# A change to a kernel

A Trainium2 kernel in raw Bass. Each change is traced through the code before it is run; then its result is given, and at the end why.

## The inputs

From the reference program:

~~~python
D_MODEL = 1024
BATCH = 1
SEQ = 1024
DEPTH = 2
GRID_W = 64
CTX_LEN = 256
EPS = 1e-6
NEG_INF = -1e30
HEAD_DIM = 64
N_Q_HEADS = (D_MODEL // 2) // HEAD_DIM
N_KV_HEADS = N_Q_HEADS // 4
Q_GROUP = N_Q_HEADS // N_KV_HEADS
WINDOW = 128
BLOCK = 128
ROPE_BASE = 10000.0
ATT_WIDTH = N_Q_HEADS * HEAD_DIM
KV_WIDTH = N_KV_HEADS * HEAD_DIM
GM_WIDTH = D_MODEL // 2
GM_GROUPS = 8
GM_GROUP_DIM = GM_WIDTH // GM_GROUPS
CHUNK = 128
Q_END = ATT_WIDTH
KV_END = Q_END + 2 * KV_WIDTH
IN_WIDTH = KV_END + 2 * GM_WIDTH
MIX_WIDTH = ATT_WIDTH + GM_WIDTH
POOL_SIZES = (2, 4, 8, 16)
POOL_GROUPS = len(POOL_SIZES)
POOL_GROUP_DIM = D_MODEL // POOL_GROUPS
D_FF_DENSE = 256 * ((8 * D_MODEL // 3 + 255) // 256)
N_EXPERTS = 8
TOP_K = 2
D_FF_EXPERT = 7 * D_MODEL // 2
N_EVEN = (DEPTH + 1) // 2
N_ODD = DEPTH // 2
kernel_name = "hybrid_window_gmlp_pool_moe_dit"
_drawn_inputs = setup_inputs
def setup_inputs(seed: int = 0) -> dict:
    key = jax.random.key(seed)
    ks = jax.random.split(key, 24)
    D = D_MODEL
    f32 = jnp.float32
    nrm = lambda k, shp, s: jax.random.normal(k, shp, f32) * s
    return {
        "x": nrm(ks[0], (BATCH, SEQ, D), 1.0),
        "c": nrm(ks[1], (BATCH, D), 1.0),
        "ctx": nrm(ks[2], (BATCH, CTX_LEN, D), 1.0),
        "c_ctx": nrm(ks[3], (D,), 1.0),
        "w_ada": nrm(ks[4], (DEPTH, D, 6 * D), D ** -0.5),
        "b_ada": nrm(ks[5], (DEPTH, 6 * D), 0.02),
        "w_in": nrm(ks[6], (N_EVEN, D, IN_WIDTH), D ** -0.5),
        "attn_sink": nrm(ks[7], (N_EVEN, N_Q_HEADS), 1.0),
        "gm_gain": 1.0 + nrm(ks[8], (N_EVEN, GM_WIDTH), 0.1),
        "gm_w_s": nrm(ks[9], (N_EVEN, GM_GROUPS, CHUNK, CHUNK), CHUNK ** -0.5),
        "gm_b_s": 1.0 + nrm(ks[10], (N_EVEN, GM_GROUPS, CHUNK), 0.1),
        "w_out": nrm(ks[11], (N_EVEN, MIX_WIDTH, D), MIX_WIDTH ** -0.5),
        "ffn_w_gate": nrm(ks[12], (N_EVEN, D, D_FF_DENSE), D ** -0.5),
        "ffn_w_up": nrm(ks[13], (N_EVEN, D, D_FF_DENSE), D ** -0.5),
        "ffn_w_down": nrm(ks[14], (N_EVEN, D_FF_DENSE, D), D_FF_DENSE ** -0.5),
        "pool_w": nrm(ks[15], (N_ODD, POOL_GROUPS, POOL_GROUP_DIM, POOL_GROUP_DIM), POOL_GROUP_DIM ** -0.5),
        "pool_scale": 1.0 + nrm(ks[16], (N_ODD, D), 0.1),
        "router_w": nrm(ks[17], (N_ODD, D, N_EXPERTS), D ** -0.5),
        "moe_w_gate": nrm(ks[18], (N_ODD, N_EXPERTS, D, D_FF_EXPERT), D ** -0.5),
        "moe_w_up": nrm(ks[19], (N_ODD, N_EXPERTS, D, D_FF_EXPERT), D ** -0.5),
        "moe_w_down": nrm(ks[20], (N_ODD, N_EXPERTS, D_FF_EXPERT, D), D_FF_EXPERT ** -0.5),
        "final_gain": 1.0 + nrm(ks[21], (D,), 0.1),
    }
def setup_inputs(seed=0):
    import zlib
    import numpy as np
    out = dict(_drawn_inputs(seed))
    spreads = {}
    factors = {'attn_sink': 31.127}
    for name, (base, spread) in spreads.items():
        noise = np.random.default_rng([zlib.crc32(name.encode()), seed]).standard_normal(out[name].shape)
        drawn = base * np.exp(spread * noise) if base else spread * noise
        out[name] = __import__('jax').numpy.asarray(drawn.astype(out[name].dtype))
    for name, factor in factors.items():
        out[name] = (out[name] * factor).astype(out[name].dtype)
    return out
~~~

## The kernel

This version passes the check below. Parts that the changes do not touch are left out, as marked.

~~~python
from contextlib import ExitStack
import numpy as np
import concourse.bass as bass
from concourse import mybir
P = 128
D = 1024
SEQ = 1024
CTX_LEN = 256
DEPTH = 2
GRID_W = 64
EPS = 1e-6
NEG_INF = -1e30
HEAD = 64
Q_HEADS = D // 2 // HEAD
KV_WIDTH = Q_HEADS // 4 * HEAD
Q_END = Q_HEADS * HEAD
KV_END = Q_END + 2 * KV_WIDTH
GM_GROUPS = 8
# ... lines 19 to 21 left out
FF_DENSE = 2816
FF_EXPERT = 3584
# ... lines 24 to 29 stand in the diff
CHUNK_FF = 256
FB = CHUNK_FF // P
TOKENS = 512
TILES_PASS = TOKENS // P
EARLY_TILES = 3
ROUND = 16
# ... lines 36 to 59 left out
    out["band"] = np.stack([full[:, tile[i], tile[i]] for i in (0, 1, TX - 1)], 1)
# ... lines 61 to 75 left out
    def sem(name):
        used.append(nc.alloc_semaphore(f"{phase}_{name}"))
        return used[-1]
    ctx.callback(clear)
    return sem
def modulation_phase(nc, mod, dram, keep, first_load):
    F, R = mybir.dt.float32, mybir.dt.float32r
    ACT, ALU = mybir.ActivationFunctionType, mybir.AluOpType
    ctx = ExitStack()
    with ctx:
        def sb(n, s, d=F):
            return ctx.enter_context(nc.sbuf_tensor(f"mod_{n}", s, d))
        def ps(n, s):
            bank = ctx.enter_context(nc.psum_tensor(f"mod_{n}_ps", [P, 512], F))
            if len(s) == 3:
                return bank[:, 0:s[1] * s[2]].rearrange("p (a b) -> p a b", a=s[1])
            return bank[:, 0:s[1]]
        sem = phase_semaphores(nc, ctx, "mod")
# ... lines 94 to 98 left out
        c_silu = keep["c_silu"]
# ... lines 100 to 108 left out
        col_ps = [ps(f"col{i}", [P, 4, 2]) for i in range(2)]
        turn_ps = [ps(f"turn{i}", [P, TOKENS]) for i in range(3)]
# ... lines 111 to 178 left out
        def _(act):
# ... lines 180 to 193 left out
            for first, tiles, col in GROUPS:
                w = tiles * P
                for k in range(KD):
# ... lines 197 to 199 left out
                    act.activation(x_full[:, i % 2, 0:w], turn_ps[i % 3][:, 0:w], ACT.Identity,
                                   scale=keep["attn_cols"][:, col, k:k + 1], bias=keep["attn_cols"][:, col + 1, k:k + 1])\
# ... lines 202 to 207 left out
        def _(dve):
# ... lines 209 to 218 left out
            def columns_of(n):
                dve.wait_ge(col_mm, n + 1)
                vec, half = n // 2, (n % 2) * 4
# ... lines 222 to 244 left out
            for first, tiles, _ in GROUPS:
                for k in range(KD):
                    dve.wait_ge(rounded, i + 1)
                    here = slice(first * P, (first + tiles) * P)
# ... lines 249 to 255 stand in the diff
    with ctx:
        def sb(n, s, d=F):
            return ctx.enter_context(nc.sbuf_tensor(f"proj_{n}", s, d))
        def ps(n, s):
            bank = ctx.enter_context(nc.psum_tensor(f"proj_{n}_ps", [P, 512], F))
            if len(s) == 3:
                return bank[:, 0:s[1] * s[2]].rearrange("p (a b) -> p a b", a=s[1])
            return bank[:, 0:s[1]]
        sem = phase_semaphores(nc, ctx, "proj")
        W = 256
# ... lines 266 to 274 left out
        roped = [sb(f"roped{i}", [P, 2 * W], R) for i in range(2)]
# ... lines 276 to 291 stand in the diff
            rows = w_in.rearrange("a (k p) f -> p (a k) f", p=P)
            for i, piece in enumerate(PIECES):
                if i >= 2:
                    sp.wait_ge(mm, last_unit[i - 2] + 1)
                to, done = raw[i % 2], raw_ld[i % 2]
                at = {"q0": 0, "q1": W, "kv": Q_END, "u0": KV_END, "u1": KV_END + W, "v0": KV_END + 2 * W,
                      "v1": KV_END + 3 * W}[piece]
                if i > 0:
                    sp.dma_start(to[:, :, :], rows[:, :, at:at + W]).then_inc(done, 16)
                if i == 0:
                    sp.dma_start(cos[:, :, :], dram["cos"].rearrange("(t p) f -> p t f", p=P)).then_inc(tab_ld, 16)
                    sp.dma_start(sin[:, :, :], dram["sin"].rearrange("(t p) f -> p t f", p=P)).then_inc(tab_ld, 16)
# ... lines 304 to 306 left out
        def _(pe):
            def turn(u):
                if who[u] == "act":
                    return
                i = turns.index(u)
# ... lines 312 to 314 left out
                for j in range(4):
# ... lines 316 to 321 stand in the diff
                    pe.wait_ge(left[who[u - 4]], nth[u - 4])
                bank = out_ps[u % 4]
                here = slice(t * P, (t + 1) * P)
                for k in range(KD):
                    wh, wl = w_hi[i % 2][:, k, :], w_lo[i % 2][:, k, :]
                    pe.matmul(bank[:, :], keep["x_hi"][:, k, here], wh, start=(k == 0), stop=False)
                    pe.matmul(bank[:, :], keep["x_hi"][:, k, here], wl, start=False, stop=False)
                    last = pe.matmul(bank[:, :], keep["x_lo"][:, k, here], wh, start=False, stop=(k == KD - 1))
# ... lines 330 to 335 stand in the diff
            def round_piece(i):
# ... lines 337 to 342 left out
                act.activation(w_hi[i % 2][:, :, :], raw[i % 2][:, :, :], ACT.Copy).then_inc(rounded, 1)
            def copy_turned(u):
# ... lines 345 to 350 stand in the diff
                else:
                    act.activation(keep["k_parts"][:, :, t * P:(t + 1) * P], turn_ps[i % 2][:, :, :], ACT.Copy)\
                       .then_inc(turned_out, 1)
# ... lines 354 to 360 stand in the diff
                if who[u] == "act":
                    act.wait_ge(mm, u + 1)
                    half = int(PIECES[i][1])
                    to = (keep["u"] if PIECES[i][0] == "u" else keep["v_gm"])[:, t, half * W:(half + 1) * W]
                    act.activation(to, out_ps[u % 4][:, :], ACT.Gelu_apprx_tanh).then_inc(left["act"], 1)
                    if PIECES[i][0] == "v":
                        act.wait_ge(left["act"], nth[u])
                        if gelus:
                            act.wait_ge(squared, gelus)
                        gelus += 1
                        act.activation(square[:, :], to, ACT.Square, accum_out=keep["v_sums"][:, t, half:half + 1])\
                           .then_inc(squared, 1)
        @block.vector
        def _(dve):
            chain_n = [0]
            def link(ins):
# ... lines 377 to 383 left out
            def rotate(u, t, heads):
# ... lines 385 to 389 left out
                halves = "p (h a s f) -> p h a s f"
                for s in range(2):
                    o = with_sin[:, 0:n].rearrange(halves, h=heads, a=2, s=2)[:, :, :, s, :]
                    x = bank[:, 0:n].rearrange(halves, h=heads, a=2, s=2)[:, :, :, 1 - s, :]
                    y = sin[:, t:t + 1, :].rearrange("p o (a s f) -> p o a s f", a=2, s=2)[:, :, :, s, :]
                    last = dve.tensor_tensor(o, x, y.to_broadcast([P, heads, 2, HEAD // 4]), ALU.mult)
                link(last)
# ... lines 397 to 410 stand in the diff
                if n >= 2:
                    dve.wait_ge(turned, n - 1)
                if PIECES[i] != "kv":
# ... lines 414 to 430 left out
                    last = dve.tensor_tensor(parts[:, :, 1, d, :], whole, parts[:, :, 0, d, :].bitcast(F), ALU.subtract)
# ... lines 432 to 437 stand in the diff
    ACT, ALU, AX = mybir.ActivationFunctionType, mybir.AluOpType, mybir.AxisListType
    ctx = ExitStack()
    with ctx:
        def sb(n, s, d=F):
            return ctx.enter_context(nc.sbuf_tensor(f"att_{n}", s, d))
        def ps(n, s):
            return ctx.enter_context(nc.psum_tensor(f"att_{n}_ps", s, F))
        sem = phase_semaphores(nc, ctx, "att")
        CTX = TC * P
        GROUP = Q_HEADS // (KV_WIDTH // HEAD)
        KEYS = 3 * P + CTX
        mask_r = sb("mask_r", [P, 3 * P], R)
        ident_r = sb("ident_r", [P, P], R)
        w_mod = [sb(f"w_mod{i}", [P, KD // 2, D]) for i in range(2)]
        w_mod_ld, summed = [sem(f"w_mod_ld{i}") for i in range(2)], sem("summed")
# ... lines 453 to 455 left out
        sink_exp, sums, total, inverse = ([sb(f"{n}{i}", [P, 1]) for i in range(3)] for n in ("sink_exp", "sums", "total", "inverse"))
        PROBS = 4
        prob = [sb(f"prob{i}", [P, KEYS]) for i in range(PROBS)]
        prob_t = [sb(f"prob_t{i}", [P, 3 + TC, GROUP, P]) for i in range(2)]
        NEAR = 512
        FAR = NEAR - CTX
        score_ps = [ps(f"score{i}", [P, 1024]) for i in range(2)]
        turn_ps = ps("turn", [P, 1024])
        out_ps = [ps(f"out{i}", [P, 512]) for i in range(2)]
        ld, made, scored, chain, minus_ok, exp_ok = (sem(n) for n in ("ld", "made", "scored", "chain", "minus", "exp"))
# ... lines 466 to 471 stand in the diff
        block = ctx.enter_context(nc.Block())
        @block.sync
        def _(sp):
# ... lines 475 to 487 stand in the diff
            def score(s):
                n, h = STEPS[s]
                first, last, at = band(n)
                side = h // GROUP
                near, far = score_ps[s % 2][:, NEAR:NEAR + last - first], score_ps[s % 2][:, FAR:NEAR]
                if s == 0:
                    pe.wait_ge(made, 2)
                if s >= 2:
                    pe.wait_ge(exp_ok, s - 1)
                q = keep["q_parts"][:, h, n * P:(n + 1) * P]
                for part in range(2):
# ... lines 499 to 505 stand in the diff
                pe.wait_ge(scaled, s + 1)
                if s:
                    pe.wait_ge(copied, s)
                for j in range((last - first + CTX) // P):
                    x = pe.transpose(turn_ps[:, FAR + j * P:FAR + (j + 1) * P], prob[s % PROBS][:, j * P:(j + 1) * P],
                                     keep["ident"][:, :])
                x.then_inc(turned, 1)
            def value(g, quarter):
# ... lines 514 to 516 left out
                cols = slice(side * HEAD, (side + 1) * HEAD)
# ... lines 518 to 523 left out
                for odd, m in parts[quarter * len(parts) // 4:(quarter + 1) * len(parts) // 4]:
                    at, tile = tiles[m]
# ... lines 526 to 530 left out
            S = len(STEPS)
# ... lines 532 to 539 left out
        def _(dve):
# ... lines 541 to 545 left out
            def maxima(s):
                n, h = STEPS[s]
                first, last, _ = band(n)
                dve.wait_ge(scored, s + 1)
                link(dve.reduce_max(top[:, h:h + 1], score_ps[s % 2][:, FAR:NEAR + last - first], AX.X))
                dve.tensor_scalar(minus[n % 2][:, h:h + 1], top[:, h:h + 1], sinks[:, h:h + 1], -1.0, ALU.max, ALU.mult)\
                   .then_inc(minus_ok, 1)
            def inverse_of(s):
                b = s % 3
# ... lines 555 to 560 stand in the diff
                dve.tensor_copy(keep["att"][:, h // 2:(h + GROUP) // 2, n * P:(n + 1) * P],
                                out_ps[g % 2][:, 0:GROUP // 2 * P].rearrange("p (a q) -> p a q", q=P)).then_inc(written, 1)
            def add_modulation(m):
                i, k = divmod(m, KD)
                to, c = keep["mod_sum"][:, i, :], keep["c_silu"][:, 0, k:k + 1]
                j = m // (KD // 2)
                w = w_mod[j % 2][:, m % (KD // 2), :]
                dve.wait_ge(w_mod_ld[j % 2], 16 * (j // 2 + 1))
                if k == 0:
                    dve.tensor_scalar(to, w, c, None, ALU.mult).then_inc(summed, 1)
                else:
                    dve.wait_ge(summed, m)
# ... lines 573 to 588 stand in the diff
        def _(act):
            act.wait_ge(ld, 32)
            act.activation(ident_r[:, :], keep["ident"][:, :], ACT.Copy).then_inc(made, 1)
            act.activation(mask_r[:, :], prob[0][:, 0:3 * P], ACT.Copy).then_inc(made, 1)
            def exps(s):
                n, h = STEPS[s]
                first, last, _ = band(n)
                b, less, keys = s % 3, minus[n % 2][:, h:h + 1], last - first + CTX
                act.wait_ge(minus_ok, s + 1)
                if s >= PROBS:
                    act.wait_ge(turned, s - PROBS + 1)
# ... lines 600 to 613 stand in the diff
                g, h, keys = s // GROUP, s % GROUP, last - first + CTX
                act.wait_ge(turned, s + 1)
                if g >= 2:
                    act.wait_ge(valued, g - 1)
                act.activation(prob_t[g % 2][:, 0:keys // P, h, :],
                               turn_ps[:, FAR:FAR + keys].rearrange("p (a q) -> p a q", q=P), ACT.Copy).then_inc(copied, 1)
            S = len(STEPS)
            for s in range(S + 4):
                if s >= 4:
# ... lines 623 to 630 stand in the diff
    ctx = ExitStack()
    with ctx:
        def sb(n, s, d=F):
            return ctx.enter_context(nc.sbuf_tensor(f"mix_{n}", s, d))
        def ps(n, s):
            bank = ctx.enter_context(nc.psum_tensor(f"mix_{n}_ps", [P, 512], F))
            if len(s) == 3:
                return bank[:, 0:s[1] * s[2]].rearrange("p (a b) -> p a b", a=s[1])
# ... lines 639 to 654 stand in the diff
        gain = sb("gain", [P, GM])
# ... lines 656 to 662 left out
        ssum, sroot, srstd = (sb(n, [P, TX]) for n in ("ssum", "sroot", "srstd"))
# ... lines 664 to 670 stand in the diff
            sem(n) for n in ("made", "vec_mm", "vec_ok", "col_mm", "gate_mm", "gate_ok", "mod_st"))
        w_turned, w_copied, summed, rooted, rstd_ok, v_ok, mixed, gm_ok = (
            sem(n) for n in ("w_turned", "w_copied", "summed", "rooted", "rstd_ok", "v_ok", "mixed", "gm_ok"))
# ... lines 674 to 684 left out
        def _(sp):
            sp.dma_start(w_s[:, :, :], gm["w_s"].rearrange("a g t s -> t (a g) s")).then_inc(w_s_ld, 16)
            sp.dma_start(gain[:, :], gm["gain"][0, :].partition_broadcast(P)).then_inc(gain_ld, 16)
            blocks = gm["w_out"].rearrange("a (k p) f -> p (a k) f", p=P)
            for b in range(BLOCKS):
                k = slice(b * KB, (b + 1) * KB)
                sp.dma_start(w_raw[:, k, :], blocks[:, k, :]).then_inc(w_ld[b], 16)
# ... lines 692 to 700 stand in the diff
                    sp.wait_ge(x_st[t % 2], stores(t - 2))
# ... lines 702 to 718 stand in the diff
                if t >= TILES_PASS:
                    pool.dma_start(dram["xn"][t * P:(t + 1) * P, :], x_norm[t]).then_inc(x_st[t % 2], 16)
            for i in range(2):
# ... lines 722 to 739 stand in the diff
                if g >= 2:
# ... lines 741 to 752 stand in the diff
                    pe.wait_ge(gm_ok, GM_GROUPS)
                if t >= 2:
                    pe.wait_ge(cat_split, 2 * (t - 1))
                for j in range(4):
                    x = pe.transpose(turn_ps[t % 2][:, j, :], keep["u"][:, t, j * P:(j + 1) * P], keep["ident"][:, :])
                x.then_inc(turned, 1)
            def project(t):
# ... lines 760 to 765 left out
                for half in range(2):
                    bank = y_ps[2 * (t % 2) + half]
                    cols = slice(half * 512, (half + 1) * 512)
# ... lines 769 to 779 left out
        def _(act):
# ... lines 781 to 787 left out
            for i in range(2):
                act.wait_ge(w_turned, i + 1)
                act.activation(w_s_t[:, 4 * i:4 * i + 4, :], turn_ps[i][:, :, :], ACT.Copy).then_inc(w_copied, 1)
            for b in range(1, BLOCKS):
                round_w(b)
            def round_cat(t):
                for half in range(2):
# ... lines 795 to 798 left out
                    act.activation(cat_hi[t % 2][:, 4 * half:4 * half + 4, :], by_feature(t, half), ACT.Copy)\
                       .then_inc(cat_rounded, 1)
# ... lines 801 to 807 stand in the diff
                act.wait_ge(squared, t + 1)
                act.activation(sroot[:, t:t + 1], ssum[:, t:t + 1], ACT.Sqrt, scale=1.0 / D, bias=eps[:, 0:1]).then_inc(s_root, 1)
                act.wait_ge(s_rstd, t + 1)
                act.activation(x_norm[t], x_new[t % 2][:, :], ACT.Copy, scale=srstd[:, t:t + 1]).then_inc(x_normed, 1)
# ... lines 812 to 817 left out
        def _(dve):
            dve.memset(eps[:, :], EPS).then_inc(summed, 1)
            dve.tensor_tensor(v_sum[:, :], keep["v_sums"][:, :, 0], keep["v_sums"][:, :, 1], ALU.add).then_inc(summed, 1)
# ... lines 821 to 824 left out
            def scale_v(t):
                dve.scalar_tensor_tensor(keep["v_gm"][:, t, :], keep["v_gm"][:, t, :], rstd[:, t:t + 1], gain[:, :],
                                         ALU.mult, ALU.mult).then_inc(v_ok, 1)
            def rest_w(b):
# ... lines 829 to 838 stand in the diff
                dve.scalar_tensor_tensor(keep["u"][:, :, cols], gm_ps[g % 2][:, :, :], bias[:, g:g + 1], keep["u"][:, :, cols],
                                         ALU.add, ALU.mult).then_inc(gm_ok, 1)
# ... lines 841 to 860 left out
                scale_v(t)
# ... lines 862 to 871 stand in the diff
            rest_cat(0)
            dve.wait_ge(col_mm, 1)
            for i, (layer, vector) in enumerate(REST_VECTORS):
# ... lines 875 to 881 stand in the diff
                dve.tensor_copy(keep["gate0"][:, half * 512:(half + 1) * 512], gate_ps[half][:, :]).then_inc(gate_ok, 1)
# ... lines 883 to 887 left out
def pool_phase(nc, pool_scale, ident, dram, keep):
    F, R = mybir.dt.float32, mybir.dt.float32r
    ACT, ALU = mybir.ActivationFunctionType, mybir.AluOpType
    ctx = ExitStack()
    with ctx:
        def sb(n, s, d=F):
            return ctx.enter_context(nc.sbuf_tensor(f"pool_{n}", s, d))
        def ps(n, s):
            bank = ctx.enter_context(nc.psum_tensor(f"pool_{n}_ps", [P, 512], F))
            if len(s) == 3:
                return bank[:, 0:s[1] * s[2]].rearrange("p (a b) -> p a b", a=s[1])
            return bank[:, 0:s[1]]
        sem = phase_semaphores(nc, ctx, "pool")
        LEAD = 5
        G = len(POOL_SIZES)
        GD = D // G
        band, edge, weights, x_norm = (keep[n] for n in ("pool_band", "pool_edge", "pool_weights", "xn_rows"))
        shift, scale, gate, scales = (sb(n, [P, D]) for n in ("shift", "scale", "gate", "scales"))
# ... lines 906 to 910 left out
        scaled = sb("scaled", [P, D])
# ... lines 912 to 918 left out
        turn_ps = [ps(f"turn{i}", [P, 4, P]) for i in range(2)]
        y_ps = [ps(f"y{i}", [P, 512]) for i in range(4)]
# ... lines 921 to 1018 left out
            def copy_turned(t):
                for half in range(2):
                    act.wait_ge(turned, 2 * t + half + 1)
                    if t >= 2:
                        act.wait_ge(y_mm, t - 1)
                    act.activation(diff_t[t % 2][:, 4 * half:4 * half + 4, :], turn_ps[half][:, :, :], ACT.Copy)\
                       .then_inc(turned_out, 1)
# ... lines 1026 to 1104 left out
    F, I = mybir.dt.float32, mybir.dt.int32
# ... lines 1106 to 1108 left out
        def sb(n, s, d=F):
            return ctx.enter_context(nc.sbuf_tensor(f"route_{n}", s, d))
        def ps(n, s):
            bank = ctx.enter_context(nc.psum_tensor(f"route_{n}_ps", [P, 512], F))
            if len(s) == 3:
                return bank[:, 0:s[1] * s[2]].rearrange("p (a b) -> p a b", a=s[1])
            return bank[:, 0:s[1]]
        sem = phase_semaphores(nc, ctx, "route")
        E = N_EXPERTS
        router = sb("router", [P, KD, E])
        before = sb("before", [P, P])
# ... lines 1120 to 1144 left out
        started, ended, here, part, counts = (sb(n, [P, M, E]) for n in ("started", "ended", "here", "part", "counts"))
        count, above, table_f = sb("count", [P, M]), sb("above", [P, M, len(WIDTHS)]), sb("table_f", [P, 2, M])
        width_of = sb("width_of", [P, len(WIDTHS)])
        half_of, halves = sb("half_of", [P, TOKENS // ROUND]), sb("halves", [P, E, TOKENS // ROUND])
# ... lines 1149 to 1157 left out
        turn_ps = [ps(f"turn{i}", [P, TOKENS]) for i in range(3)]
# ... lines 1159 to 1163 left out
        ld, turned, h_ok, logit_mm, chain, exp_ok, either_ok, ranked, placed, listed = (
            sem(n) for n in ("ld", "turned", "h_ok", "logit_mm", "chain", "exp_ok", "either_ok", "ranked",
                             "placed", "listed"))
# ... lines 1167 to 1328 left out
    F, I = mybir.dt.float32, mybir.dt.int32
# ... lines 1330 to 1332 left out
        def sb(n, s, d=F):
            return ctx.enter_context(nc.sbuf_tensor(f"out_{n}", s, d))
        sem = phase_semaphores(nc, ctx, "out")
# ... lines 1336 to 1344 left out
        stored, summed, written = sem("stored"), sem("summed"), sem("written")
# ... lines 1346 to 1394 left out
def expert_mlp_phase(nc, name, shape, weights, columns, ident, rows_of, y_rows, table, aside=None, gate_row=None, results=None, y_out=None, last_stored=None, x_rows=None):
    F, R = mybir.dt.float32, mybir.dt.float32r
# ... lines 1397 to 1401 left out
        def sb(n, s, d=F):
            return ctx.enter_context(nc.sbuf_tensor(f"{name}_{n}", s, d))
        def ps(n):
            return ctx.enter_context(nc.psum_tensor(f"{name}_{n}", [P, TOKENS], F))
# ... lines 1406 to 1408 left out
        sem = phase_semaphores(nc, ctx, name)
# ... lines 1410 to 1427 left out
        y_ps = [ps(f"y{i}") for i in range(4)]
# ... lines 1429 to 1437 left out
        halves_added, y_whole = sem("halves"), sem("y_wh")
# ... lines 1439 to 2039 left out
def backbone(nc, a, tables, out):
    F, R, I = mybir.dt.float32, mybir.dt.float32r, mybir.dt.int32
    dram = dict(tables)
    for name, shape, dtype in (("pool_mod", [4, D], F), ("x2", [SEQ, D], F), ("x3", [SEQ + TOKENS, D], F),
                               ("xn", [SEQ + TOKENS, D], F)):
        dram[name] = nc.dram_tensor(f"scratch_{name}", shape, dtype).ap()
    outer = ExitStack()
    with outer:
        outer.enter_context(nc.allow_non_contiguous_dma(reason="small vectors and tables, one number to a partition"))
        def sb(stack, n, s, d=F):
            return stack.enter_context(nc.sbuf_tensor(n, s, d))
        keep = {
            "ident": sb(outer, "ident", [P, P]),
            "ffn_cols": sb(outer, "ffn_cols", [P, 3, KD]),
            "moe_cols": sb(outer, "moe_cols", [P, 3, KD]),
            "weight": sb(outer, "weight", [P, TOP_K, TX]),
            "token_of": sb(outer, "token_of", [P, LISTED_TILES], I),
# ... lines 2057 to 2067 left out
        with left:
            keep["attn_cols"] = left.enter_context(nc.sbuf_tensor("attn_cols", [P, 4, KD], F))
            keep["c_silu"] = left.enter_context(nc.sbuf_tensor("c_silu", [P, 2, KD], F))
            with right:
                with tokens_side:
                    for name in ("x_hi", "x_lo"):
                        keep[name] = tokens_side.enter_context(nc.sbuf_tensor(name, [P, KD, SEQ + CTX_LEN], R))
                    keep["w_first_raw"] = nc.alloc_sbuf_tensor_at("w_first_raw", [P, KD, CHUNK_FF], F, offset=nc.sbuf_base)
                    keep["w_first_lo"] = tokens_side.enter_context(nc.sbuf_tensor("w_first_lo", [P, KD, CHUNK_FF], R))
                    keep["first_ld"] = outer.enter_context(nc.semaphore("first_ld"))
                    def first_load(sp):
# ... lines 2079 to 2095 stand in the diff
                                                        "w_out": a["w_out"]}, dram, keep)
        def tile_rows(y):
            return lambda p, t: y[bass.ds((p * TILES_PASS + t) * P, P), :]
        def token_tile(pool, p, t, to):
# ... lines 2100 to 2130 left out
        class results:
# ... lines 2132 to 2134 left out
            def name_rows(pool, p):
                here = bass.ds(p * TILES_PASS, TILES_PASS)
# ... lines 2137 to 2168 left out
        return nc.dram_tensor(name, a.shape, mybir.dt.from_np(a.dtype), kind="ExternalInput").ap()
# ... lines 2170 to 2177 left out
~~~

## The check

Each version is built for the chip and then run in the instruction-level simulator with its race detector on. The run must end, and the outputs must be finite and agree with the reference within bounds. A version can fail by a data race, a semaphore race, a deadlock, NaN or inf, wrong values, a read of memory that it has not written, or a refusal by the build. The simulator fills memory that was never written with NaN and refuses most reads of bytes that still belong to an earlier tile.

## Change 1, to the kernel above

~~~diff
--- before.py
+++ after.py
@@ -24,6 +24,8 @@
 N_EXPERTS = 8
 TOP_K = 2
 REST_VECTORS = [(0, v) for v in range(2, 6)] + [(1, v) for v in range(6)]
+PROJ_VECTORS = 5
+VEC_ROWS = 2 * len(REST_VECTORS)
 KD = D // P
 TX = SEQ // P
 TC = CTX_LEN // P
@@ -249,7 +251,7 @@
                     dve.tensor_tensor(keep["x_lo"][:, k, here], x_full[:, i % 2, 0:tiles * P],
                                       keep["x_hi"][:, k, here].bitcast(F), ALU.subtract).then_inc(split, 1)
                     i += 1
-def projection_phase(nc, w_in, dram, keep):
+def projection_phase(nc, w_in, w_ada, dram, keep):
     F, R = mybir.dt.float32, mybir.dt.float32r
     ACT, ALU = mybir.ActivationFunctionType, mybir.AluOpType
     ctx = ExitStack()
@@ -276,16 +278,27 @@
         square = sb("square", [P, W])
         out_ps = [ps(f"out{i}", [P, W]) for i in range(4)]
         turn_ps = [ps(f"turn{i}", [P, 4, P]) for i in range(2)]
+        vec_ps = ps("vec", [P, 512])
+        w_mod = [nc.alloc_sbuf_tensor_at(f"proj_w_mod{i}", [P, KD // 2, D], F, offset=keep["q_parts_at"] + i * (KD // 2) * D * 4)
+                 for i in range(2)]
+        mod_acc = [nc.alloc_sbuf_tensor_at(f"proj_mod_acc{i}", [P, D], F, offset=keep["k_parts_at"] + i * D * 4) for i in range(2)]
+        w_mod_ld = [sem(f"w_mod_ld{i}") for i in range(2)]
+        summed, pick_ok, vec_mm, vec_out = (sem(n) for n in ("summed", "pick_ok", "vec_mm", "vec_out"))
         tab_ld, raw_ld = sem("tab_ld"), [sem(f"raw_ld{i}") for i in range(2)]
         rounded, split, mm, turned, turned_out, ready, chain, squared = (
             sem(n) for n in ("rounded", "split", "mm", "turned", "turned_out", "ready", "chain", "squared"))
         left = {"dve": sem("left_dve"), "act": sem("left_act")}
-        PIECES = ["u0", "q0", "q1", "kv", "u1", "v0", "v1"]
+        PIECES = ["u0", "u1", "v0", "v1", "q0", "q1", "kv"]
         UNITS = [(i, t) for i, piece in enumerate(PIECES) for t in range(TX + TC if piece == "kv" else TX)]
         who = ["act" if PIECES[i][0] in "uv" else "dve" for i, _ in UNITS]
         nth = [who[:u + 1].count(who[u]) for u in range(len(UNITS))]
         turns = [u for u, w in enumerate(who) if w == "dve"]
         last_unit = [max(u for u, (j, _) in enumerate(UNITS) if j == i) for i in range(len(PIECES))]
+        MOD_PIECES = 4
+        SUMS = PROJ_VECTORS * KD
+        MOD_LOADS = 2 * PROJ_VECTORS
+        reduced_at = [10 + 7 * i for i in range(PROJ_VECTORS)]
+        ROUND_AT, REST_AT = 3, 4
         block = ctx.enter_context(nc.Block())
         @block.sync
         def _(sp):
@@ -316,6 +329,16 @@
                     last = pe.transpose(turn_ps[i % 2][:, j, :], roped[i % 2][:, j * P:(j + 1) * P].bitcast(F),
                                         keep["ident"][:, :])
                 last.then_inc(turned, 1)
+            def reduce(v):
+                if v == 0:
+                    pe.wait_ge(pick_ok, 2)
+                pe.wait_ge(summed, (v + 1) * KD)
+                for half in range(2):
+                    row = 2 * v + half
+                    last = pe.matmul(vec_ps[0:VEC_ROWS, :], keep["pick"][:, VEC_ROWS - 1 - row:2 * VEC_ROWS - 1 - row],
+                                     mod_acc[v % 2][:, half * 512:(half + 1) * 512], start=(row == 0),
+                                     stop=(row == 2 * PROJ_VECTORS - 1))
+                last.then_inc(vec_mm, 1)
             for u, (i, t) in enumerate(UNITS):
                 pe.wait_ge(split, i + 1)
                 if u >= 4:
@@ -330,6 +353,8 @@
                 last.then_inc(mm, 1)
                 if u >= 1:
                     turn(u - 1)
+                if u in reduced_at:
+                    reduce(reduced_at.index(u))
             turn(len(UNITS) - 1)
         @block.scalar
         def _(act):
@@ -345,6 +370,11 @@
                 i = turns.index(u)
                 piece, t = PIECES[UNITS[u][0]], UNITS[u][1]
                 act.wait_ge(turned, i + 1)
+                if i == 0:
+                    act.wait_ge(summed, SUMS)
+                if piece == "kv" and t == 0:
+                    act.wait_ge(vec_mm, PROJ_VECTORS)
+                    act.activation(keep["vec_part"][:, :], vec_ps[0:VEC_ROWS, :], ACT.Copy).then_inc(vec_out, 1)
                 if piece[0] == "q":
                     to = keep["q_parts"][:, 4 * int(piece[1]):4 * int(piece[1]) + 4, t * P:(t + 1) * P]
                     act.activation(to, turn_ps[i % 2][:, :, :], ACT.Copy, scale=float(HEAD) ** -0.5).then_inc(turned_out, 1)
@@ -354,7 +384,7 @@
             round_piece(0)
             gelus = 0
             for u, (i, t) in enumerate(UNITS):
-                if t == 1 and i + 1 < len(PIECES):
+                if t == ROUND_AT and i + 1 < len(PIECES):
                     round_piece(i + 1)
                 if u >= 2 and who[u - 2] == "dve":
                     copy_turned(u - 2)
@@ -397,14 +427,32 @@
                 if heads == 4:
                     dve.sem_inc(left["dve"], 1)
                 link(dve.tensor_tensor(with_cos[:, 0:n], with_cos[:, 0:n], with_sin[:, 0:n], ALU.add))
+            def add_modulation(m):
+                v, k = divmod(m, KD)
+                to, c = mod_acc[v % 2][:, :], keep["c_silu"][:, 0, k:k + 1]
+                j = m // (KD // 2)
+                w = w_mod[j % 2][:, m % (KD // 2), :]
+                dve.wait_ge(w_mod_ld[j % 2], 16 * (j // 2 + 1))
+                if k == 0:
+                    if v >= 2:
+                        dve.wait_ge(vec_mm, v - 1)
+                    dve.tensor_scalar(to, w, c, None, ALU.mult).then_inc(summed, 1)
+                else:
+                    dve.wait_ge(summed, m)
+                    dve.scalar_tensor_tensor(to, w, c, to, ALU.mult, ALU.add).then_inc(summed, 1)
             rest(0)
-            dve.wait_ge(tab_ld, 32)
+            units = MOD_PIECES * TX
             for u, (i, t) in enumerate(UNITS):
-                if t == 1 and i + 1 < len(PIECES):
+                if t == REST_AT and i + 1 < len(PIECES):
                     rest(i + 1)
+                if u < units:
+                    for m in range(u * SUMS // units, (u + 1) * SUMS // units):
+                        add_modulation(m)
                 if who[u] != "dve":
                     continue
                 n = turns.index(u)
+                if n == 0:
+                    dve.wait_ge(tab_ld, 32)
                 dve.wait_ge(mm, u + 1)
                 if n:
                     dve.wait_ge(ready, n)
@@ -432,6 +480,17 @@
                 last.then_inc(ready, 1)
         @block.gpsimd
         def _(pool):
+            pool.memset(keep["pick"][:, :], 0.0).then_inc(pick_ok, 1)
+            pool.wait_ge(pick_ok, 1)
+            pool.memset(keep["pick"][:, VEC_ROWS - 1:VEC_ROWS], 1.0).then_inc(pick_ok, 1)
+            for j in range(MOD_LOADS):
+                layer, vec = REST_VECTORS[j // 2]
+                if j >= 2:
+                    pool.wait_ge(summed, (j - 1) * KD // 2)
+                rows = slice(j % 2 * D // 2, (j % 2 + 1) * D // 2)
+                pool.dma_start(w_mod[j % 2][:, :, :], w_ada[layer, rows, vec * D:(vec + 1) * D].rearrange("(k p) f -> p k f", p=P))\
+                    .then_inc(w_mod_ld[j % 2], 16)
+            pool.wait_ge(vec_out, 1)
             pool.wait_ge(turned_out, len(turns))
 def attention_phase(nc, sink, w_ada, dram, keep):
     F, R = mybir.dt.float32, mybir.dt.float32r
@@ -466,6 +525,7 @@
         turned, copied, valued, scaled, inverse_ok, written = (
             sem(n) for n in ("turned", "copied", "valued", "scaled", "inverse_ok", "written"))
         STEPS = [(n, h) for n in range(TX) for h in range(Q_HEADS)]
+        VECTORS = REST_VECTORS[PROJ_VECTORS:]
         def band(n):
             first, last = max(0, n - 1) * P, min(TX, n + 2) * P
             return first, last, first - (n - 1) * P
@@ -475,13 +535,13 @@
             sp.dma_start(prob[0][:, 0:3 * P], dram["mask"]).then_inc(ld, 16)
             sp.dma_start(sinks[:, :], sink[0, :].partition_broadcast(P)).then_inc(ld, 16)
             def load_mod(j):
-                layer, vec = REST_VECTORS[j // 2]
+                layer, vec = VECTORS[j // 2]
                 if j >= 2:
                     sp.wait_ge(summed, (j - 1) * KD // 2)
                 rows = slice(j % 2 * D // 2, (j % 2 + 1) * D // 2)
                 sp.dma_start(w_mod[j % 2][:, :, :], w_ada[layer, rows, vec * D:(vec + 1) * D].rearrange("(k p) f -> p k f", p=P))\
                   .then_inc(w_mod_ld[j % 2], 16)
-            for j in range(2 * len(REST_VECTORS)):
+            for j in range(2 * len(VECTORS)):
                 load_mod(j)
         @block.tensor
         def _(pe):
@@ -499,7 +559,10 @@
                     k = keep["k_parts"][:, 2 * side + part, :]
                     pe.matmul(near, q, k[:, first:last], start=(part == 0), stop=False)
                     pe.matmul(far, q, k[:, TX * P:TX * P + CTX], start=(part == 0), stop=(part == 1))
-                pe.matmul(near, ident_r[:, :], mask_r[:, at:at + last - first], start=False, stop=True).then_inc(scored, 1)
+                blocks = slice(1 if first == n * P else 0, (last - first) // P, 2)
+                masked = near.rearrange("p (b k) -> p b k", k=P)[:, blocks, :]
+                mask = mask_r[:, at:at + last - first].rearrange("p (b k) -> p b k", k=P)[:, blocks, :]
+                pe.matmul(masked, ident_r[:, :], mask, start=False, stop=True).then_inc(scored, 1)
             def turn(s):
                 n, h = STEPS[s]
                 first, last, _ = band(n)
@@ -555,6 +618,11 @@
                 dve.wait_ge(exp_ok, s + 1)
                 link(dve.tensor_tensor(total[b][:, :], sums[b][:, :], sink_exp[b][:, :], ALU.add))
                 dve.reciprocal(inverse[b][:, :], total[b][:, :]).then_inc(inverse_ok, 1)
+                n, h = STEPS[s]
+                first, last, _ = band(n)
+                row = prob[s % PROBS][:, 0:last - first + CTX]
+                dve.wait_ge(inverse_ok, s + 1)
+                dve.tensor_scalar(row, row, inverse[b][:, 0:1], None, ALU.mult).then_inc(scaled, 1)
             def finish(g):
                 n, h = STEPS[g * GROUP]
                 dve.wait_ge(valued, g + 1)
@@ -573,16 +641,16 @@
                     dve.scalar_tensor_tensor(to, w, c, to, ALU.mult, ALU.add).then_inc(summed, 1)
             dve.wait_ge(ld, 32)
             S = len(STEPS)
-            SHARES = len(REST_VECTORS) * KD
+            SHARES = len(VECTORS) * KD
             LEAD = 4
             for s in range(S + 9):
                 if s < S:
                     maxima(s)
-                if 1 <= s <= S:
-                    inverse_of(s - 1)
                 for m in range(max(0, s - LEAD) * SHARES // (S - LEAD), max(0, s + 1 - LEAD) * SHARES // (S - LEAD)):
                     if m < SHARES:
                         add_modulation(m)
+                if 1 <= s <= S:
+                    inverse_of(s - 1)
                 if s >= 12 and (s - 12) % GROUP == 0:
                     finish((s - 12) // GROUP)
         @block.scalar
@@ -600,14 +668,6 @@
                 act.activation(sink_exp[b][:, :], sinks[:, h:h + 1], ACT.Exp, bias=less)
                 act.activation(prob[s % PROBS][:, 0:keys], score_ps[s % 2][:, FAR:FAR + keys], ACT.Exp, bias=less,
                                accum_out=sums[b][:, :]).then_inc(exp_ok, 1)
-            def divide(s):
-                n, h = STEPS[s]
-                first, last, _ = band(n)
-                b, keys = s % 3, last - first + CTX
-                act.wait_ge(inverse_ok, s + 1)
-                act.wait_ge(exp_ok, s + 1)
-                row = prob[s % PROBS][:, 0:keys]
-                act.activation(row, row, ACT.Copy, scale=inverse[b][:, :]).then_inc(scaled, 1)
             def copy_turned(s):
                 n, h = STEPS[s]
                 first, last, _ = band(n)
@@ -623,8 +683,6 @@
                     copy_turned(s - 4)
                 if s < S:
                     exps(s)
-                if 1 <= s <= S:
-                    divide(s - 1)
 def mixer_output_phase(nc, b_ada, gm, dram, keep):
     F, R = mybir.dt.float32, mybir.dt.float32r
     ACT, ALU = mybir.ActivationFunctionType, mybir.AluOpType
@@ -639,16 +697,14 @@
             return bank[:, 0:s[1]]
         sem = phase_semaphores(nc, ctx, "mix")
         GM = D // 2
-        V = len(REST_VECTORS)
         KB = 2
         BLOCKS = KD // KB
         w_hi = sb("w_hi", [P, KD, D], R)
         w_raw = nc.alloc_sbuf_tensor_at("mix_w_raw", [P, KD, D], F, offset=nc.sbuf_base)
         w_lo = sb("w_lo", [P, KD, D], R)
-        picks = sb("picks", [P, V, V])
-        first = sb("first", [V, P])
-        vec_bias = sb("vec_bias", [V, D])
-        vec = sb("vec", [V, D])
+        first = sb("first", [VEC_ROWS, 2, P])
+        vec_bias = sb("vec_bias", [VEC_ROWS, 512])
+        vec = sb("vec", [VEC_ROWS, 512])
         w_s = sb("w_s", [P, GM_GROUPS, P])
         w_s_t = sb("w_s_t", [P, GM_GROUPS, P])
         bias = sb("bias", [P, GM_GROUPS])
@@ -664,7 +720,7 @@
         gm_ps = [ps(f"gm{i}", [P, TX, HEAD]) for i in range(2)]
         turn_ps = [ps(f"turn{i}", [P, 4, P]) for i in range(2)]
         y_ps = [ps(f"y{i}", [P, 512]) for i in range(4)]
-        vec_ps, col_ps, gate_ps = y_ps[0:2], y_ps[2][:, 0:KD * V].rearrange("p (k v) -> p k v", v=V), (y_ps[3], y_ps[1])
+        vec_ps, col_ps, gate_ps = y_ps[0], y_ps[2][:, 0:4 * VEC_ROWS].rearrange("p (j r) -> p j r", r=VEC_ROWS), (y_ps[3], y_ps[1])
         w_s_ld, gain_ld, vec_ld, bias_ld, x_ld = sem("w_s_ld"), sem("gain_ld"), sem("vec_ld"), sem("bias_ld"), [sem(f"x_ld{i}") for i in range(2)]
         w_ld, w_rounded, w_split = [sem(f"w_ld{b}") for b in range(BLOCKS)], sem("w_rounded"), sem("w_split")
         made, vec_mm, vec_ok, col_mm, gate_mm, gate_ok, mod_st = (
@@ -692,9 +748,9 @@
                 if b == 0:
                     at = 0
                     for layer, vectors in ((0, range(2, 6)), (1, range(6))):
-                        rows = b_ada[layer, vectors[0] * D:(vectors[-1] + 1) * D].rearrange("(v d) -> v d", d=D)
-                        sp.dma_start(vec_bias[at:at + len(vectors), :], rows).then_inc(vec_ld, 16)
-                        at += len(vectors)
+                        rows = b_ada[layer, vectors[0] * D:(vectors[-1] + 1) * D].rearrange("(r d) -> r d", d=512)
+                        sp.dma_start(vec_bias[at:at + 2 * len(vectors), :], rows).then_inc(vec_ld, 16)
+                        at += 2 * len(vectors)
                     sp.dma_start(bias[:, :], gm["b_s"].rearrange("a g t -> t (a g)")).then_inc(bias_ld, 16)
             for t in range(TX):
                 if t >= 2:
@@ -702,17 +758,19 @@
                     sp.wait_ge(x_normed, t - 1)
                 sp.dma_start(x_new[t % 2][:, :], x_tiles[t]).then_inc(x_ld[t % 2], 16)
                 if t == 1:
-                    sp.wait_ge(vec_ok, 2)
-                    sp.dma_start(dram["pool_mod"][0:3, :], vec[4:7, :]).then_inc(mod_st, 16)
-                    sp.dma_start(dram["pool_mod"][3:4, :], vec[9:10, :]).then_inc(mod_st, 16)
+                    sp.wait_ge(vec_ok, 1)
+                    halves = dram["pool_mod"].rearrange("v (h d) -> (v h) d", h=2)
+                    sp.dma_start(halves[0:6, :], vec[8:14, :]).then_inc(mod_st, 16)
+                    sp.dma_start(halves[6:8, :], vec[18:20, :]).then_inc(mod_st, 16)
             sp.wait_ge(mod_st, 32)
         @block.gpsimd
         def _(pool):
-            pool.memset(picks[:, :, :], 0.0)
-            pool.memset(first[:, :], 0.0).then_inc(made, 1)
+            pool.memset(first[:, :, :], 0.0).then_inc(made, 1)
             pool.wait_ge(made, 1)
-            pool.memset(picks[:, :, :].rearrange("p a b -> p (a b)")[:, 0:V * V:V + 1], 1.0)
-            pool.memset(first[0:1, :], 1.0).then_inc(made, 1)
+            pool.memset(first[0:1, 0, :], 1.0)
+            pool.memset(first[0:2, 1, :], 1.0).then_inc(made, 1)
+            pool.wait_ge(made, 2)
+            pool.memset(first[0:1, 1, :], 0.0).then_inc(made, 1)
             for t in range(TX):
                 pool.wait_ge(x_normed, t + 1)
                 pool.dma_start(dram["x2"][t * P:(t + 1) * P, :], x_new[t % 2][:, :]).then_inc(x_st[t % 2], 16)
@@ -722,18 +780,19 @@
                 pool.wait_ge(x_st[i], stores(TX - 2 + i))
         @block.tensor
         def _(pe):
-            pe.wait_ge(made, 2)
-            for half in range(2):
-                for i in range(V):
-                    x = pe.matmul(vec_ps[half][0:V, :], picks[:, i, :], keep["mod_sum"][:, i, half * 512:(half + 1) * 512],
-                                  start=(i == 0), stop=(i == V - 1))
-                x.then_inc(vec_mm, 1)
-                if half == 0:
-                    pe.wait_ge(w_s_ld, 16)
-                    for g in range(GM_GROUPS):
-                        x = pe.transpose(turn_ps[g // 4][:, g % 4, :], w_s[:, g, :], keep["ident"][:, :])
-                        if g % 4 == 3:
-                            x.then_inc(w_turned, 1)
+            for i in range(PROJ_VECTORS, len(REST_VECTORS)):
+                for half in range(2):
+                    row = 2 * i + half
+                    pe.matmul(vec_ps[0:VEC_ROWS, :], keep["pick"][:, VEC_ROWS - 1 - row:2 * VEC_ROWS - 1 - row],
+                              keep["mod_sum"][:, i - PROJ_VECTORS, half * 512:(half + 1) * 512],
+                              start=(row == 2 * PROJ_VECTORS), stop=False)
+            pe.matmul(vec_ps[0:VEC_ROWS, :], keep["ident"][0:VEC_ROWS, 0:VEC_ROWS], keep["vec_part"][:, :], start=False, stop=True)\
+              .then_inc(vec_mm, 1)
+            pe.wait_ge(w_s_ld, 16)
+            for g in range(GM_GROUPS):
+                x = pe.transpose(turn_ps[g // 4][:, g % 4, :], w_s[:, g, :], keep["ident"][:, :])
+                if g % 4 == 3:
+                    x.then_inc(w_turned, 1)
             pe.wait_ge(w_copied, 2)
             pe.wait_ge(v_ok, TX)
             for g in range(GM_GROUPS):
@@ -741,12 +800,13 @@
                     pe.wait_ge(gm_ok, g - 1)
                 pe.matmul(gm_ps[g % 2][:, :, :], w_s_t[:, g, :], keep["v_gm"][:, :, g * HEAD:(g + 1) * HEAD],
                           start=True, stop=True).then_inc(mixed, 1)
-            pe.wait_ge(vec_ok, 2)
-            for k in range(KD):
-                x = pe.transpose(col_ps[:, k, :], vec[:, k * P:(k + 1) * P], keep["ident"][0:V, 0:V])
+            pe.wait_ge(vec_ok, 1)
+            for j in range(4):
+                x = pe.transpose(col_ps[:, j, :], vec[:, j * P:(j + 1) * P], keep["ident"][0:VEC_ROWS, 0:VEC_ROWS])
             x.then_inc(col_mm, 1)
+            pe.wait_ge(made, 3)
             for half in range(2):
-                x = pe.matmul(gate_ps[half][:, :], first[:, :], vec[:, half * 512:(half + 1) * 512], start=True, stop=True)
+                x = pe.matmul(gate_ps[half][:, :], first[:, half, :], vec[:, :], start=True, stop=True)
                 x.then_inc(gate_mm, 1)
             def turn(t):
                 if t == 0:
@@ -801,7 +861,7 @@
             def norm(t):
                 act.wait_ge(x_ok, t + 1)
                 if t < TILES_PASS:
-                    act.wait_ge(vec_mm, 2)
+                    act.wait_ge(vec_mm, 1)
                 elif t >= TILES_PASS + 2:
                     act.wait_ge(x_st[t % 2], stores(t - 2))
                 act.activation(x_norm[t], x_new[t % 2][:, :], ACT.Square, accum_out=ssum[:, t:t + 1]).then_inc(squared, 1)
@@ -829,10 +889,9 @@
                 k = slice(b * KB, (b + 1) * KB)
                 dve.wait_ge(w_rounded, b + 1)
                 dve.tensor_tensor(w_lo[:, k, :], w_raw[:, k, :], w_hi[:, k, :].bitcast(F), ALU.subtract).then_inc(w_split, 1)
-            def vectors(half):
-                here = slice(half * 512, (half + 1) * 512)
-                dve.wait_ge(vec_mm, half + 1)
-                dve.tensor_tensor(vec[:, here], vec_ps[half][0:V, :], vec_bias[:, here], ALU.add).then_inc(vec_ok, 1)
+            def vectors():
+                dve.wait_ge(vec_mm, 1)
+                dve.tensor_tensor(vec[:, :], vec_ps[0:VEC_ROWS, :], vec_bias[:, :], ALU.add).then_inc(vec_ok, 1)
             def gate(g):
                 cols = slice(g * HEAD, (g + 1) * HEAD)
                 dve.wait_ge(mixed, g + 1)
@@ -862,10 +921,9 @@
             dve.wait_ge(vec_ld, 32)
             for b in range(2):
                 rest_w(b)
-            vectors(0)
+            vectors()
             for b in range(2, BLOCKS):
                 rest_w(b)
-            vectors(1)
             dve.wait_ge(bias_ld, 16)
             for g in range(GM_GROUPS):
                 gate(g)
@@ -875,7 +933,8 @@
                 if vector >= 3:
                     cols = keep["ffn_cols"] if layer == 0 else keep["moe_cols"]
                     slot, added = {3: (1, 0.0), 4: (0, 1.0), 5: (2, 0.0)}[vector]
-                    x = dve.tensor_scalar(cols[:, slot, :], col_ps[:, :, i], added, None, ALU.add)
+                    x = dve.tensor_scalar(cols[:, slot, :].rearrange("p (h j) -> p h j", h=2),
+                                          col_ps[:, :, 2 * i:2 * i + 2].rearrange("p j h -> p h j"), added, None, ALU.add)
             x.then_inc(gate_ok, 1)
             for half in range(2):
                 dve.wait_ge(gate_mm, half + 1)
@@ -2079,17 +2138,18 @@
                         piece = a["w_in"].rearrange("a (k p) f -> p (a k) f", p=P)[:, :, KV_END:KV_END + CHUNK_FF]
                         sp.dma_start(keep["w_first_raw"][:, :, :], piece).then_inc(keep["first_ld"], 16)
                     modulation_phase(nc, a, dram, keep, first_load)
-                    for name, shape in (("u", [P, TX, D // 2]), ("v_gm", [P, TX, D // 2]), ("v_sums", [P, TX, 2])):
+                    for name, shape in (("pick", [P, 2 * VEC_ROWS - 1]), ("vec_part", [VEC_ROWS, 512]), ("u", [P, TX, D // 2]), ("v_gm", [P, TX, D // 2]), ("v_sums", [P, TX, 2])):
                         keep[name] = right.enter_context(nc.sbuf_tensor(name, shape, F, side="right"))
                     for name, shape, dtype in (("q_parts", [P, Q_HEADS, SEQ], R), ("k_parts", [P, 4, SEQ + CTX_LEN], R),
                                                ("v", [P, TX + TC, KV_WIDTH], F)):
                         keep[name] = right_short.enter_context(nc.sbuf_tensor(name, shape, dtype, side="right"))
-                    projection_phase(nc, a["w_in"], dram, keep)
+                        keep[f"{name}_at"] = nc.sbuf_top
+                    projection_phase(nc, a["w_in"], a["w_ada"], dram, keep)
                 keep["gate0"] = left.enter_context(nc.sbuf_tensor("gate0", [P, D], F))
                 keep["att"] = left.enter_context(nc.sbuf_tensor("att", [P, Q_HEADS // 2, SEQ], F))
                 x_first_at = nc.sbuf_base
                 keep["x_first"] = nc.alloc_sbuf_tensor_at("x_first", [P, TILES_PASS, D], F, offset=x_first_at)
-                with nc.sbuf_tensor("mod_sum", [P, len(REST_VECTORS), D], F) as keep["mod_sum"]:
+                with nc.sbuf_tensor("mod_sum", [P, len(REST_VECTORS) - PROJ_VECTORS, D], F) as keep["mod_sum"]:
                     with right_short:
                         attention_phase(nc, a["attn_sink"], a["w_ada"], dram, keep)
                     mixer_output_phase(nc, a["b_ada"], {"x": a["x"], "w_s": a["gm_w_s"], "b_s": a["gm_b_s"], "gain": a["gm_gain"],
~~~

### Trace

**Step 1. Hunks in order.**
- Constants: `PROJ_VECTORS = 5`, `VEC_ROWS = 20`.
- Projection: adds `vec_ps`, `w_mod` over `q_parts`, `mod_acc` over `k_parts`, and semaphores `w_mod_ld`, `summed`, `pick_ok`, `vec_mm`, `vec_out`. `PIECES` is reordered.
- Projection PE: `reduce` after units 10, 17, 24, 31, 38.
- Projection ACT: waits on `summed` and `vec_mm`, a copy to `vec_part`, rounding at t = 3.
- Projection DVE: `add_modulation`, rest at t = 4, `tab_ld` wait moved. Pool: `pick` memsets and ten loads.
- Attention: five `VECTORS`, mask matmul on alternate blocks, the divide moved from ACT to DVE, modulation placed before `inverse_of`.
- Mixer: 20 half rows of 512 in `vec` and `vec_bias`, 20 rows in `first`; one `vec_ps`; new `col_ps` layout, `pool_mod` stores, waits for 2 on `vec_ok` and `vec_mm` become 1.
- Backbone: `pick`, `vec_part`, `*_at` addresses, smaller `mod_sum`.

**Step 2. Overlays in projection.** `q_parts` holds 8·1024·4 = 32768 B; two `w_mod` of 4·1024·4 = 16384 B fill it exactly. `k_parts` holds 20480 B; `mod_acc` needs 8192. The `_at` value is taken right after each right-side allocation, so it is the tensor's low address if `sbuf_top` is the right-hand frontier, which its use indicates. ACT's first write of `q_parts` follows `act.wait_ge(summed, SUMS)`, 40, after the last read of `w_mod`. Its first write of `k_parts` follows `act.wait_ge(vec_mm, PROJ_VECTORS)`, after PE's last read of `mod_acc`.

**Step 3. Loads.** Pool load j = 2 waits for `summed` 4, after m = 0..3 used buffer 0; j = 9 waits for 32, after m = 28..31 used buffer 1. DVE waits for 16·(j//2+1) on each buffer's own semaphore. Load j+2 starts only after DVE has consumed load j, so a buffer never has two loads in flight.

**Step 4. Can PE and DVE block each other?** DVE performs m from u·40//32. m = 16 falls at u = 13 and needs `vec_mm` 1, from PE unit 10. That unit needs `split` 2, from `rest(1)` at DVE u = 4. m = 24 falls at u = 19, needing PE unit 17 and `split` 3, from `rest(2)` at u = 12. m = 32 falls at u = 26, needing PE unit 24 and `split` 4, from `rest(3)` at u = 20. In the other direction `reduce` needs 8, 16, 24, 32, 40, which DVE reaches at u = 6, 12, 19, 25, 31 without needing a later reduction. No cycle.

**Step 5. ACT's place in that order.** `round_piece(4)` is at ACT u = 27, before the wait for 40 sums at u = 34 (copy of unit 32). `round_piece(5)` at u = 35 feeds `rest(5)` at DVE u = 36 and PE unit 40. `round_piece(6)` at u = 43 follows the copy of unit 40, which needs only PE's turn after unit 41. The load of piece 6 needs unit 39. The copy of kv t = 0 occurs at ACT u = 50, and `vec_mm` 5 comes after PE unit 38. Units 0..31 are now all ACT's, so `turns` is 32..57, and `nth` is recomputed from the order. `first_load` still supplies u0, which stays first.

**Step 6. Picks and banks.** `pick` has 39 columns with the one at 19. Slice 19−row to 39−row places it at column row. The first reduction writes all 20 rows with start, and later ones add zeros elsewhere. Projection uses 4 + 2 + 1 = 7 banks, and `vec_ps` has its own, so no other start clears its bits. `pe.wait_ge(pick_ok, 2)` covers both memsets. `mod_acc[v % 2]` is overwritten after `vec_mm` v − 1, which is reduction v − 2.

**Step 7. Space.** Right side grows by 156 + 2048 B in projection. Several sizes and overlays stand in left-out lines, so the total cannot be formed. Attention loses 20 KiB of `mod_sum`.

**Step 8. Mask matmul.** n = 0: two blocks, own block 0, slice(1, 2, 2) gives block 1 and mask columns 256..383 since `at` = 128. n = 4: blocks 0 and 2. n = 7: block 0. The skipped block is always the query's own, where distances stay under 128, equal to `WINDOW`; the mask's construction is left out, but a two-sided window of 128 gives zeros there. Could the missing stop on the own block matter? The PSUM page of the Trainium skill says `last_mm` has no observable effect. `scored` is still on the last matmul, and `near` occupies its own bank.

**Step 9. The removed `divide`.** It carried ACT's waits on `inverse_ok` and `exp_ok`. Does something still stop `exps(s)` from overwriting `sums[s % 3]` and `sink_exp[s % 3]` before DVE reads step s−3? `exps(s)` waits for `minus_ok` s+1, from `maxima(s)`. DVE issued `inverse_of(s-3)` in iteration s−2, and its add passes through `link` and then the `inverse_ok` wait. Those reads finished before `maxima(s)`.

**Step 10. The new scaling.** The row is read after `exp_ok` s+1, and the scalar after `dve.wait_ge(inverse_ok, s + 1)`, which meets the Vector page's warning about a stale [P,1] operand. It is in place with exact overlap. PE turns it after `scaled` s+1, and ACT reuses the buffer after `turned` s−3. `inverse[b]` is rewritten three steps later on the same strict FIFO queue, behind many waited instructions.

**Step 11. Attention progress.** Scaling of s−1 now needs `maxima(s)`, as before through ACT's `exps(s)`. PE's loop is left out, but `scaled` is available from the same prior scores. At DVE s = 12 `finish(0)` comes after scaling of step 11, so the former supply holds. The last finish is s = 72, g = 15. Sums: 40 over 60 steps, and index i is 0..4 in `mod_sum`.

**Step 12. Mixer vectors.** Rows 10..19 come from `mod_sum` with start at row 10. The identity matmul adds `vec_part` for rows 0..9. Bias rows are 0:8 and 8:20. `pool_mod` gets vectors 4, 5, 6 from rows 8:14 and vector 9 from 18:20. Column index is h·4 + j on both sides, since row r = 2i + h holds channels h·512 + j·128 + p.

**Step 13. Mixer ordering.** `first` selects rows 0 and 1, and PE waits for `made` 3; the row-0 memset without an increment precedes the `made` 2 one on the same core's share. `x_norm` for t < 4 may lie over `mod_sum`; `vec_mm` 1 follows every PE read of it. `vec_ps` is `y_ps[0]`, read before `vec_ok` 1, which PE awaits. The `pool_mod` stores follow that value too.

**Step 14. Weighing.** No wait lacks its increment and no index misses. The riskiest new accesses are ACT's writes of `q_parts` and `k_parts` over live modulation buffers, closed by `act.wait_ge(summed, SUMS)` and `act.wait_ge(vec_mm, PROJ_VECTORS)`. What remains open is space in projection and hidden lines. A pass is expected.

Verdict before the run: it passes the check (chance of passing: 84 in 100).

### Result

The version deadlocked.

~~~text
DeadlockException: Deadlock detected!
simulate(): machine quiescent with 5 timeline(s) still parked — deadlock:
  The program has branches, so an instruction said to be still to come may never run.
  Core 0: PL is stuck at I-2902 (UnconditionalBranch, just after kernel.py:491): proj_turned_out (Sem117) is 24 and must be >= 26. Everything found on this core that adds to it has run; ACT I-2390 (Activation, kernel.py:382) is the last in program order.
  Core 0: SP is stuck at I-2910 (EventSemaphore, just after kernel.py:313): barrier_Pool_Activation_PE_DVE_SP_release (Sem97) is 0 and must be >= 1. PL I-2913 (EventSemaphore, just before kernel.py:76) would add 4, but comes 3 instructions after I-2902, where PL is stuck; 15 more instructions would add to it.
  Core 0: DVE is stuck at I-2908 (EventSemaphore, just after kernel.py:479): barrier_Pool_Activation_PE_DVE_SP_release (Sem97) is 0 and must be >= 1. PL I-2913 (EventSemaphore, just before kernel.py:76) would add 4, but comes 3 instructions after I-2902, where PL is stuck; 15 more instructions would add to it.
  Core 0: ACT is stuck at I-2904 (EventSemaphore, just after kernel.py:382): barrier_Pool_Activation_PE_DVE_SP_release (Sem97) is 0 and must be >= 1. PL I-2913 (EventSemaphore, just before kernel.py:76) would add 4, but comes 3 instructions after I-2902, where PL is stuck; 15 more instructions would add to it.
  ... the rest is left out
~~~

## Trying a fix

The message says that PL waits for `proj_turned_out` to reach 26 and that it stands at 24, with everything that adds to it already run. The count comes from `pool.wait_ge(turned_out, len(turns))`. The `dve` units are 8 of q0, 8 of q1 and 10 of kv, so `turns` is 32..57, 26 entries. ACT issues `copy_turned(u - 2)` only inside its loop, whose last u is 57, so units 56 and 57 are never copied. The old order ended in v0 and v1, whose iterations drained every dve unit. The new `PIECES` line ends in kv and set the fault off. SP, DVE and ACT wait only at the barrier behind PL. A repair has to supply both missing copies, which also fill `k_parts` for kv t = 8 and 9. Lowering the count would leave those columns wrong. PE already ends with `turn(len(UNITS) - 1)`; ACT needs the matching tail.

~~~diff
--- before.py
+++ after.py
@@ -401,4 +401,6 @@
                         act.activation(square[:, :], to, ACT.Square, accum_out=keep["v_sums"][:, t, half:half + 1])\
                            .then_inc(squared, 1)
+            for u in range(len(UNITS) - 2, len(UNITS)):
+                copy_turned(u)
         @block.vector
         def _(dve):
~~~

The two added copies raise `turned_out` from 24 to 26. They wait for `turned` 25 and 26, which PE supplies by `turn(56)` in its last iteration and `turn(57)` after it, so no new cycle arises, and no buffer is added. The deadlock hid everything after projection: the strided mask matmul, the scaling on DVE and the 20-row vectors in the mixer. Those traced as sound, but a second fault or a wrong value there remains the main risk. Chance of passing: 85 in 100.

The patched version passed the check.

The run confirms that the two tail copies end the hang and that the rest of the change passes with them. The patched version was not run on a chip. The patch cures the fault and gives up nothing. Running ACT's loop two trips longer, with its other work guarded, would also do. One reading in the try is off: "whose iterations drained every dve unit" credits v0 and v1, but the first two u1 trips, straight after kv, did that.

## Why change 1 failed

ACT copies unit u − 2 while visiting unit u, so the last two units get their copies only if two more trips, or a tail, follow. The rule comes from `if u >= 2 and who[u - 2] == "dve":`.

Before the change, `u1` came straight after `kv`, and its first two trips supplied the copies. A chip would be harmed too: nothing else adds to the semaphore, and the Trainium skill's page "Debugging Trainium Hangs" lists unsatisfiable semaphore waits as a cause of hangs (not run).

The trace in hindsight. Step 5 went wrong. It wrote "`turns` is 32..57" and followed the ACT copies to "kv t = 0 occurs at ACT u = 50", but never ran the last trip. It took for granted that the copies would finish inside the loop. The absence of a tail was visible, since ACT's unit loop is followed directly by `@block.vector`, and the final wait of Pool was printed in the diff.

Step 14's "No wait lacks its increment" is therefore false. Step 4's "No cycle" holds for the modulation waits it covers, but this hang is a missing increment and no cycle. Step 2 placed the first writes of `q_parts` and `k_parts` rightly; it did not ask whether every tile of `k_parts` gets written.

To carry over. When a change reorders the work list of a software-pipelined loop, run the last trips on every engine and compare the number of lagged steps issued with the final wait's count. A loop may have needed no tail only because the old last items took no lagged step.
